# A change to a kernel

A Trainium2 kernel in Tile for eight cores. Each change is traced through the code before it is run; then its result is given, and at the end why.

## The inputs

From the reference program:

~~~python
D_MODEL = 2048
BATCH = 1
SEQ = 1024
DEPTH = 1
DEC_BATCH = 1
DEC_SEQ = 256
PAST_LEN = 128
GRID_W = 64
NA_HEADS = 8
NA_HEAD_DIM = 128
NA_WIDTH = NA_HEADS * NA_HEAD_DIM
NA_WIN_ROWS = 8
NA_WIN_COLS = 16
ML_HEADS = 4
ML_HEAD_DIM = 256
ML_WIDTH = ML_HEADS * ML_HEAD_DIM
ML_CHUNK = 64
ML_CONV_W = 5
MIX_WIDTH = NA_WIDTH + ML_WIDTH
N_GATE_COLS = 2 * 2 * ML_HEADS
PROJ_COLS = 4 * NA_WIDTH + 5 * ML_WIDTH + N_GATE_COLS
RMS_EPS = 1e-6
kernel_name = 'hymba_na2d_mlstm_bidir_encoder'
_drawn_inputs = setup_float32
def setup_float32(seed: int = 0) -> dict:
    key = jax.random.key(0)
    ks = jax.random.split(key, 12)
    nrm = jax.random.normal
    x_prompt = nrm(ks[0], (BATCH, SEQ, D_MODEL), jnp.float32)
    x_sample = nrm(ks[1], (DEC_BATCH, DEC_SEQ, D_MODEL), jnp.float32)
    ln_w = 1.0 + 0.02 * nrm(ks[2], (DEPTH, D_MODEL), jnp.float32)
    w_in = nrm(ks[3], (DEPTH, D_MODEL, PROJ_COLS), jnp.float32) * (D_MODEL ** -0.5)
    na_rpb = 0.1 * nrm(ks[4], (DEPTH, NA_HEADS, 2 * NA_WIN_ROWS - 1, 2 * NA_WIN_COLS - 1), jnp.float32)
    ml_conv_w = nrm(ks[5], (DEPTH, ML_CONV_W, 2 * ML_WIDTH), jnp.float32) * (ML_CONV_W ** -0.5)
    ml_conv_b = 0.02 * nrm(ks[6], (DEPTH, 2 * ML_WIDTH), jnp.float32)
    ig_b = 0.1 * nrm(ks[7], (DEPTH, 2, 1, ML_HEADS), jnp.float32)
    fg_b = jnp.linspace(3.0, 6.0, ML_HEADS, dtype=jnp.float32)[None, None, None, :] + 0.1 * nrm(ks[8], (DEPTH, 2, 1, ML_HEADS), jnp.float32)
    ml_gate_b = jnp.concatenate([ig_b, fg_b], axis=2)
    ml_norm_w = 1.0 + 0.02 * nrm(ks[9], (DEPTH, ML_WIDTH), jnp.float32)
    w_out = nrm(ks[10], (DEPTH, MIX_WIDTH, D_MODEL), jnp.float32) * (MIX_WIDTH ** -0.5)
    final_norm_w = 1.0 + 0.02 * nrm(ks[11], (D_MODEL,), jnp.float32)
    return {'x_prompt': x_prompt, 'x_sample': x_sample, 'ln_w': ln_w, 'w_in': w_in, 'na_rpb': na_rpb,
            'ml_conv_w': ml_conv_w, 'ml_conv_b': ml_conv_b, 'ml_gate_b': ml_gate_b, 'ml_norm_w': ml_norm_w,
            'w_out': w_out, 'final_norm_w': final_norm_w}
def setup_float32(seed=0):
    import zlib
    import numpy as np
    out = dict(_drawn_inputs(seed))
    spreads = {}
    factors = {'ln_w': 6.038, 'na_rpb': 7.48, 'ml_conv_b': 8.0, 'ml_norm_w': 8.0, 'final_norm_w': 2.903}
    for name, (base, spread) in spreads.items():
        noise = np.random.default_rng([zlib.crc32(name.encode()), seed]).standard_normal(out[name].shape)
        drawn = base * np.exp(spread * noise) if base else spread * noise
        out[name] = __import__('jax').numpy.asarray(drawn.astype(out[name].dtype))
    for name, factor in factors.items():
        out[name] = (out[name] * factor).astype(out[name].dtype)
    return out
def setup_inputs():
    return {k: jnp.asarray(v).astype(jnp.bfloat16) for k, v in setup_float32(0).items()}
~~~

## The kernel

This version passes the check below. Parts that the changes do not touch are left out, as marked.

~~~python
import math
import concourse.tile as tile
import concourse.bass as bass
from concourse import mybir
from concourse.masks import make_identity
from concourse.libnrt import PhysicalAddress, get_dma_mask_from_physical, logical_to_physical_core_id
from concourse.kernels.custom_comms.operand import DstId, remote_transfer
A = mybir.AluOpType
F = mybir.ActivationFunctionType
AX = mybir.AxisListType
bf = mybir.dt.bfloat16
f32 = mybir.dt.float32
G8 = [list(range(8))]
LN64 = math.log(64.0)
NEG = -1.0e30
TT = 1280
NCH = [(0, 512), (512, 512), (1024, 256)]
POOL = mybir.EngineType.Pool
def engines(src, dst, taken, count):
    free = get_dma_mask_from_physical(src, dst) & ~taken
    mine = [e for e in range(16) if free >> e & 1][:count]
    assert len(mine) == count
    return sum(1 << e for e in mine)
def input_shard_spec():
    return {
        "na_rpb": (None, ("core_a", "core_b", "hbm"), None, None),
        "ml_gate_b": (None, None, None, ("core_a", "core_b")),
        "ml_norm_w": (None, ("core_a", "core_b", "hbm")),
    }
def kernel(tc, ins, outs):
# ... lines 31 to 33 left out
    V, S, P, Q, T = nc.vector, nc.scalar, nc.gpsimd, nc.sync, nc.tensor
# ... lines 35 to 39 left out
    d_rs = nc.dram_tensor("d_rs", [TT], f32)
    d_g2 = nc.dram_tensor("d_g2", [2, TT], f32)
    d_rpb = nc.dram_tensor("d_rpb", [15, 128], bf)
    with tc.sbuf_pool(name="sb", bufs=1) as sb, tc.psum_pool(name="pj", bufs=8) as pj, \
            tc.manual_schedule(engines={mybir.EngineType.PE, mybir.EngineType.SP}):
        def tl(shape, dt, name, tag=None, bufs=None):
            kw = {}
            if tag is not None:
                kw["tag"] = tag
            if bufs is not None:
                kw["bufs"] = bufs
            return sb.tile(shape, dt, name=name, **kw)
        def ps_tile(name):
            return pj.tile([128, 512], f32, name=name, tag="pj")
        def tp_tile(name):
            return pj.tile([128, 512], f32, name=name, tag="pj")[:].bitcast(bf)
# ... lines 56 to 62 left out
        with nc.allow_non_contiguous_dma(reason="small"):
            S.dma_start(out=lnb[:], in_=ins["ln_w"][0].rearrange("(k p) -> p k", p=128))
        V.tensor_copy(out=lnw[:], in_=lnb[:])
# ... lines 66 to 82 left out
        with nc.allow_non_contiguous_dma(reason="gate columns"):
            Q.dma_start(out=w3a[:, :, 256:272], in_=w_in[:, :, 9216:9232])
        Q.dma_start(out=w3a[:, :, 0:128], in_=w_in[:, :, bass.ds(pid * 128 + 2048, 128)])
        idb = tl([128, 128], bf, "idb")
# ... lines 87 to 100 left out
        P.tensor_tensor(out=ss[:], in0=ss[:], in1=nhalf[:, 0:2], op=A.pow)
# ... lines 102 to 111 left out
        with nc.allow_non_contiguous_dma(reason="small"):
# ... lines 113 to 118 left out
        cw = tl([128, 2, 6], f32, "cw")
        V.tensor_copy(out=cw[:], in_=cwb[:])
        mnw = tl([128, 1], f32, "mnw")
        V.tensor_copy(out=mnw[:], in_=mnb[:])
        rsb = tl([128, TT], f32, "rsb")
        rs = tl([128, 10], f32, "rs")
        with nc.allow_non_contiguous_dma(reason="small"):
# ... lines 126 to 137 left out
        with nc.allow_non_contiguous_dma(reason="toeplitz"):
# ... lines 139 to 141 left out
        V.tensor_scalar(out=rs2[:], in0=rs[:], scalar1=0.5, scalar2=None, op0=A.mult)
# ... lines 143 to 153 left out
        rawq = rawt[:, 2560:5120].bitcast(f32)
        nq = tl([128, 2, TT], bf, "nq")
        rwn = tl([128, 2, 1286], bf, "rwn", tag="rw", bufs=1)
        P.memset(rwn[:, :, 0:2], 0.0)
        P.memset(rwn[:, :, 1026:1028], 0.0)
        P.memset(rwn[:, :, 1284:1286], 0.0)
        for i in range(2):
            for n, (o, l) in enumerate(NCH):
                po = o + (2 if n < 2 else 4)
                if n == 1:
                    V.tensor_copy(out=raw[:, i, o:o + l], in_=p1[i][n])
                else:
                    S.activation(raw[:, i, o:o + l], p1[i][n], F.Copy)
                V.tensor_tensor(out=rwn[:, i, po:po + l], in0=raw[:, i, o:o + l], in1=rsb[:, o:o + l], op=A.mult)
        for n, (o, l) in enumerate(NCH):
            if n == 1:
                V.tensor_copy(out=rawq[:, o:o + l], in_=p1[2][n])
            else:
                S.activation(rawq[:, o:o + l], p1[2][n], F.Copy)
        vv = tl([128, 10, 258], bf, "vv")
        P.memset(vv[:, :, 256:257], 1.0)
        gt = tl([128, 10, 16], f32, "gt")
        for b in range(10):
            p3 = ps_tile(f"p3_{b}")
            for k in range(16):
                T.matmul(p3[:, 0:272], lhsT=xT[:, k, b * 128:(b + 1) * 128], rhs=w3a[:, k, :], start=(k == 0), stop=(k == 15))
            S.activation(vv[:, b, 0:256], p3[:, 0:256], F.Copy, scale=rs[:, b:b + 1])
            S.activation(gt[:, b, :], p3[:, 256:272], F.Copy, scale=rs[:, b:b + 1])
        w3b = tl([128, 16, 384], bf, "w3b", tag="w1", bufs=1)
        for i, base in enumerate((7168, 8192)):
            Q.dma_start(out=w3b[:, :, i * 128:(i + 1) * 128], in_=w_in[:, :, bass.ds(pid * 128 + base, 128)])
        woa = tl([128, 6, 2048], bf, "woa")
        for k in range(6):
            Q.dma_start(out=woa[:, k, :], in_=w_out[:, k, :])
        acc = tl([128, 2, 1282], f32, "acc", tag="big", bufs=1)
        ag = tl([128, 2, TT], bf, "ag", tag="wt", bufs=1)
        qk = tl([128, 4, TT], bf, "qk", tag="qk", bufs=1)
        def conv(i, after=None):
            S.activation(acc[:, i, :], rwn[:, i, 0:1282], F.Identity, bias=cw[:, i, 5:6], scale=cw[:, i, 0:1])
            for j in range(1, 5):
                one = V.scalar_tensor_tensor(out=acc[:, i, :], in0=rwn[:, i, j:j + 1282], scalar=cw[:, i, j:j + 1], in1=acc[:, i, :],
                                             op0=A.mult, op1=A.add)
                if after is not None and j == 1:
                    tc.add_manual_dep(one.ins, after.ins.name, mybir.DependencyInfo(mybir.DependencyClass.NoSync, mybir.DependencyReason.DATA),
                                      reason="gates first")
            th = tl([128, 1282], f32, f"th{i}", tag="t5", bufs=2)
            S.activation(th[:], acc[:, i, :], F.Tanh, scale=0.5)
            V.scalar_tensor_tensor(out=ag[:, i, 0:1024], in0=th[:, 0:1024], scalar=1.0, in1=acc[:, i, 0:1024], op0=A.add, op1=A.mult)
            V.scalar_tensor_tensor(out=ag[:, i, 1024:1280], in0=th[:, 1026:1282], scalar=1.0, in1=acc[:, i, 1026:1282], op0=A.add, op1=A.mult)
        conv(0)
        V.scalar_tensor_tensor(out=nq[:, 0, :], in0=rawq, scalar=128.0 ** -0.5, in1=rsb[:], op0=A.mult, op1=A.mult)
        def nak(n):
            o, l = NCH[n]
            p2 = ps_tile(f"p2_{n}")
            for k in range(16):
                T.matmul(p2[:, 0:l], lhsT=w2[:, k, 0:128], rhs=xT[:, k, o:o + l], start=(k == 0), stop=(k == 15))
            V.tensor_tensor(out=nq[:, 1, o:o + l], in0=p2[:, 0:l], in1=rsb[:, o:o + l], op=A.mult)
        sgt = tl([128, TT], bf, "sgt")
        def s4(n):
            o, l = NCH[n]
            p4 = ps_tile(f"p4_{n}")
            for k in range(16):
                T.matmul(p4[:, 0:l], lhsT=w2[:, k, 128:256], rhs=xT[:, k, o:o + l], start=(k == 0), stop=(k == 15))
            gx = tl([128, 1282], f32, f"gx{n}", tag="t5", bufs=2)
            V.tensor_tensor(out=gx[:, 0:l], in0=p4[:, 0:l], in1=rsb[:, o:o + l], op=A.mult)
            S.activation(gx[:, 512:512 + l], gx[:, 0:l], F.Tanh, scale=0.5)
            V.scalar_tensor_tensor(out=sgt[:, o:o + l], in0=gx[:, 512:512 + l], scalar=1.0, in1=gx[:, 0:l], op0=A.add, op1=A.mult)
        mb = tl([128, 16, 64], bf, "mb")
        flip = tl([128, 128], bf, "flip", tag="mt", bufs=2)
# ... lines 223 to 225 left out
        for i in range(2):
            pf = ps_tile(f"pf{i}")
            T.matmul(pf[:], lhsT=flip[:], rhs=mr[:, i * 8:(i + 1) * 8, :].rearrange("p s c -> p (s c)"), start=True, stop=True)
            S.activation(mb[:, i * 8:(i + 1) * 8, :].rearrange("p s c -> p (s c)"), pf[:], F.Copy)
# ... lines 230 to 236 left out
        P.tensor_copy(out=mi[:], in_=mb[:, 3:12, :])
        P.memset(mi[0:64, 8:9, :], NEG)
        P.memset(mi[64:128, 0:1, :], NEG)
        oz = tl([128, 10, 128], bf, "oz")
        def ozb(b):
            p5 = ps_tile(f"p5_{b}")
            for k in range(16):
                T.matmul(p5[:, 0:256], lhsT=xT[:, k, b * 128:(b + 1) * 128], rhs=w3b[:, k, 0:256], start=(k == 0), stop=(k == 15))
            tz = tl([128, 1282], f32, f"tz{b}", tag="t5", bufs=2)
            S.activation(tz[:, 0:256], p5[:, 0:256], F.Tanh, scale=rs2[:, b:b + 1])
            V.scalar_tensor_tensor(out=tz[:, 128:256], in0=tz[:, 128:256], scalar=1.0, in1=p5[:, 128:256], op0=A.add, op1=A.mult)
            V.scalar_tensor_tensor(out=oz[:, b, :], in0=tz[:, 0:128], scalar=1.0, in1=tz[:, 128:256], op0=A.add, op1=A.mult)
        callt = tl([128, 5160], bf, "callt", tag="call", bufs=1)
        call = callt[:].rearrange("p (d c r e) -> p d c r e", d=2, c=10, r=2)
        def score(c):
            sl = slice(c * 128, (c + 1) * 128)
            pS = ps_tile(f"pS{c}")
            for r in range(2):
                T.matmul(pS[:, 0:128], lhsT=qkv[:, 1, r, sl], rhs=qkv[:, 0, r, sl], start=(r == 0), stop=(r == 1))
            V.tensor_tensor(out=wt[:, :, sl], in0=pS[:, 0:128].unsqueeze(1).to_broadcast([128, 2, 128]), in1=wt[:, :, sl], op=A.mult)
        orders = [([0, 1, 2, 3, 4, 5, 6, 7], [7, 6, 5, 4, 3, 2, 1, 0]), ([8, 9], [9, 8])]
        steps = [(d, o[st], o[st + 1], st) for seq in orders for st in range(len(seq[0]) - 1) for d, o in enumerate(seq)]
        kws, cfs = {}, {}
        def kwk(i):
            d, c, nx, st = steps[i]
            sl = slice(c * 128, (c + 1) * 128)
            pK = tp_tile(f"pK{i}")
            for r in range(2):
                T.transpose(pK[:, r * 128:(r + 1) * 128], qkv[:, 1, r, sl], idb[:])
            kw = tl([128, 256], bf, f"kw{i}", tag="kw", bufs=4)
            if d == 0:
                V.tensor_scalar(out=kw[:], in0=pK[:, 0:256], scalar1=ka[:, d, c:c + 1], scalar2=None, op0=A.mult)
            else:
                S.activation(kw[:], pK[:, 0:256], F.Copy, scale=ka[:, d, c:c + 1])
            kws[i] = kw
        def upd(i):
            d, c, nx, st = steps[i]
            kw = kws.pop(i)
            pU = ps_tile(f"pU{i}")
            for r in range(2):
                T.matmul(pU[:, r * 129:(r + 1) * 129], lhsT=kw[:, r * 128:(r + 1) * 128], rhs=vv[:, c, 128:257], start=True, stop=True)
            cf = tl([128, 258], f32, f"cf{i}", tag=f"cf{d}", bufs=2)
            if st == 0:
                V.tensor_copy(out=cf[:], in_=pU[:, 0:258])
            else:
                V.scalar_tensor_tensor(out=cf[:], in0=cfs[d][:], scalar=gdec[:, d, c:c + 1], in1=pU[:, 0:258], op0=A.mult, op1=A.add)
            cfs[d] = cf
            S.activation(call[:, d, nx].rearrange("p r e -> p (r e)"), cf[:], F.Copy)
        hsb = tl([128, 10, 128], f32, "hsb", tag="ag", bufs=1)
        hss = tl([128, 10], f32, "hss")
        firsts = [(0, 8), (7, 9)]
        def outc(c):
            sl = slice(c * 128, (c + 1) * 128)
            pN = ps_tile(f"pN{c}")
            for d in range(2):
                o = pN[:, d * 129:(d + 1) * 129]
                inter = c not in firsts[d]
                if inter:
                    for r in range(2):
                        T.matmul(o, lhsT=qs[d][:, r, sl], rhs=call[:, d, c, r, :], start=(r == 0), stop=False)
                T.matmul(o, lhsT=wt[:, d, sl], rhs=vv[:, c, 128:257], start=not inter, stop=True)
            pv = pN[:, 0:258].rearrange("p (d e) -> p d e", d=2)
            dn = tl([128, 2], f32, f"dn{c}", tag="dn", bufs=2)
            S.activation(dn[:], pv[:, :, 128], F.Abs)
            V.tensor_tensor(out=dn[:], in0=dn[:], in1=en[:, :, c], op=A.max)
            V.reciprocal(dn[:], dn[:])
            h0 = tl([128, 128], f32, f"h0{c}", tag="h0", bufs=2)
            S.activation(h0[:], pN[:, 0:128], F.Copy, scale=dn[:, 0:1])
            V.scalar_tensor_tensor(out=hsb[:, c, :], in0=pN[:, 129:257], scalar=dn[:, 1:2], in1=h0[:], op0=A.mult, op1=A.add)
            S.activation(h0[:], hsb[:, c, :], F.Square, accum_out=hss[:, c:c + 1])
        atA = tl([128, 8, 96], bf, "atA")
        atB = tl([128, 8, 64], bf, "atB")
        def na_keys(t):
            if t in (0, 1):
                return 0, 512, 7 - 2 * t
            if t in (6, 7):
                return 512, 512, 15 - 2 * t
            if t < 8:
                return (2 * t - 4) * 64, 576, None
            return 1024, 256, 7 - 2 * (t - 8)
        prs, pts = {}, {}
        def na1(t):
            k0, nk, a = na_keys(t)
            sx = tl([128, 640], f32, f"sx{t}", tag="sx", bufs=2)
            st2 = tl([128, 4], f32, f"st{t}", tag="st", bufs=3)
            halves = [(0, nk)] if nk <= 512 else [(0, 320), (320, 256)]
            for (o, l) in halves:
                pq = ps_tile(f"pq{t}_{o}")
                T.matmul(pq[:, 0:l], lhsT=nq[:, 0, t * 128:(t + 1) * 128], rhs=nq[:, 1, k0 + o:k0 + o + l], start=True, stop=True)
                bias = mi[:, o // 64:(o + l) // 64, :] if a is None else mb[:, a + o // 64:a + (o + l) // 64, :]
                V.tensor_tensor_reduce(out=sx[:, o:o + l], in0=pq[:, 0:l], in1=bias.rearrange("p r c -> p (r c)"), scale=1.0,
                                       scalar=(-3.0e38 if o == 0 else st2[:, 0:1]), op0=A.add, op1=A.max,
                                       accum_out=(st2[:, 0:1] if o == 0 else st2[:, 1:2]))
            V.tensor_scalar(out=st2[:, 2:3], in0=(st2[:, 0:1] if nk <= 512 else st2[:, 1:2]), scalar1=-1.0, scalar2=None, op0=A.mult)
            pr = tl([128, 576], bf, f"pr{t}", tag="pr", bufs=2)
            S.activation(pr[:, 0:nk], sx[:, 0:nk], F.Exp, bias=st2[:, 2:3], accum_out=st2[:, 3:4])
            V.reciprocal(st2[:, 3:4], st2[:, 3:4])
            V.tensor_scalar(out=pr[:, 0:nk], in0=pr[:, 0:nk], scalar1=st2[:, 3:4], scalar2=0.5, op0=A.mult, op1=A.mult)
            prs[t] = pr
        def na2(t):
            k0, nk, a = na_keys(t)
            pr = prs.pop(t)
            nb = (nk + 127) // 128
            ptp = tp_tile(f"ptp{t}")
            pt = tl([128, 5, 128], bf, f"pt{t}", tag="pt", bufs=2)
            for j in range(nb):
                kk = min(128, nk - j * 128)
                T.transpose(ptp[0:kk, j * 128:(j + 1) * 128], pr[:, j * 128:j * 128 + kk], idb[:])
            nf = nk // 128
            S.activation(pt[:, 0:nf, :].rearrange("p j q -> p (j q)"), ptp[:, 0:nf * 128], F.Copy)
            if nb > nf:
                V.tensor_copy(out=pt[0:64, nf, :], in_=ptp[0:64, nf * 128:nb * 128])
            pts[t] = pt
        def na3(t):
            k0, nk, a = na_keys(t)
            pt = pts.pop(t)
            nb = (nk + 127) // 128
            pa = ps_tile(f"pa{t}")
            for j in range(nb):
                kk = min(128, nk - j * 128)
                T.matmul(pa[:, 0:128], lhsT=vv[0:kk, k0 // 128 + j, 0:128], rhs=pt[0:kk, j, :], start=(j == 0), stop=(j == nb - 1))
            sg = sgt[:, t * 128:(t + 1) * 128]
            if t < 4:
                dst, w = atA[:, 2 * t:2 * t + 2, 0:64], 64
            elif t < 8:
                dst, w = atB[:, 2 * t - 8:2 * t - 6, :], 64
            else:
                dst, w = atA[:, 4 * (t - 8):4 * (t - 8) + 4, 64:96], 32
            V.tensor_tensor(out=dst, in0=pa[:, 0:128].rearrange("p (s q) -> p s q", q=w), in1=sg.rearrange("p (s q) -> p s q", q=w), op=A.mult)
        nat = [8, 9, 0, 1, 2, 3, 4, 5, 6, 7]
        oord = [3, 4, 2, 5, 1, 6, 0, 7, 8, 9]
        GX = {}
        def exchange_att():
            gall = tl([128, 2, 1286], bf, "gall", tag="rw", bufs=1)
            gfl = gall[:].rearrange("p a b -> p (a b)")
            GX["gA"] = gfl[:, 0:768].rearrange("p (s f) -> p s f", s=8)
            GX["gB"] = gfl[:, 768:1280].rearrange("p (s f) -> p s f", s=8)
            GX["gM"] = gfl[:, 1280:2560].rearrange("p (s f) -> p s f", s=8)
            for (dst, src) in ((GX["gA"], atA), (GX["gB"], atB)):
                with tc.collective(replica_groups=G8, shared_outs=[dst], sems=1) as cc:
                    (s0,) = cc.sems
                    n = cc.remote_dma_broadcast_einops(dst, src[:], remote_sem=s0, rearrange="R p S f -> S p R f")
                    cc.wait_inc(s0, n, acquire=[dst])
        W = {}
        def load_wob():
            wob = tl([128, 16, TT], bf, "wob", tag="xT", bufs=1)
            W["b"] = wob[:].rearrange("p k t -> p (k t)")
            for k in range(6):
                Q.dma_start(out=W["b"][:, k * 2048:(k + 1) * 2048], in_=w_out[:, 10 + k, :])
        def lhs(kt, h):
            if h == 0:
                return (GX["gA"][:, kt, 0:64] if kt < 8 else GX["gM"][:, kt - 8, 0:64])
            if h == 1:
                return (GX["gB"][:, kt, 0:64] if kt < 8 else GX["gM"][:, kt - 8, 64:128])
            return (GX["gA"][:, kt, 64:96] if kt < 8 else GX["gM"][:, kt - 8, 128:160])
        def wcol(kt, o, l):
            if kt < 6:
                return woa[:, kt, o:o + l]
            if kt < 8:
                return woc[:, (kt - 6) * 2048 + o:(kt - 6) * 2048 + o + l]
            if kt < 10:
                return wodv[:, (kt - 8) * 2048 + o:(kt - 8) * 2048 + o + l]
            return W["b"][:, (kt - 10) * 2048 + o:(kt - 10) * 2048 + o + l]
        pOs = {}
        def proj(h, kts):
            nn = 1 if h == 2 else 2
            w = 32 if h == 2 else 64
            nj = 128 // w
            if h not in pOs:
                pOs[h] = [ps_tile(f"pO{h}_{i}") for i in range(nn)]
            for kt in kts:
                for i in range(nn):
                    for j in range(nj):
                        T.matmul(pOs[h][i][j * w:(j + 1) * w, :], lhsT=lhs(kt, h), rhs=wcol(kt, j * nn * 512 + i * 512, 512),
                                 start=(kt == 0), stop=(kt == 15))
        nak(0)
        with hp():
            gtv = gt[:].rearrange("p b (j m) -> p j m b", m=4)
            gbf = tl([128, 4], f32, "gbf")
            S.activation(gbf[:], gbb[:], F.Copy)
            ngb = tl([128, 4], f32, "ngb")
            S.activation(ngb[:], gbb[:], F.Copy, scale=-1.0)
            ab = tl([128, 2, 10], f32, "ab")
            rl = tl([128, 2, 10], f32, "rl")
            for d in range(2):
                S.activation(ab[:, d, :].unsqueeze(1), gtv[:, 2 * d + 1, bass.ds(pida // 2, 1), :], F.Abs, bias=gbf[:, 2 * d + 1:2 * d + 2])
                S.activation(rl[:, d, :].unsqueeze(1), gtv[:, 2 * d + 1, bass.ds(pida // 2, 1), :], F.Relu, bias=ngb[:, 2 * d + 1:2 * d + 2], scale=-1.0)
            S.activation(ab[:], ab[:], F.Exp, scale=-1.0)
            S.activation(ab[:], ab[:], F.Ln, bias=1.0)
            tri = tl([128, 3, 128], f32, "tri", tag="tri", bufs=1)
            P.memset(tri[:], -1.0)
            P.affine_select(out=tri[:, 0, :], in_=tri[:, 0, :], pattern=[[1, 128]], compare_op=A.is_ge, fill=0.0, base=0, channel_multiplier=-1)
            P.affine_select(out=tri[:, 1, :], in_=tri[:, 1, :], pattern=[[-1, 128]], compare_op=A.is_ge, fill=0.0, base=0, channel_multiplier=1)
            pg = ps_tile("pg")
            for d in range(2):
                for i, x in enumerate((rl, ab)):
# ... lines 433 to 441 left out
            tot = fa[:, 1]
            V.tensor_tensor_scan(out=pre[:, 0, 1:8], data0=tot[:, 0, 0:7], data1=zr[:].to_broadcast([128, 7]), initial=0.0, op0=A.add, op1=A.add)
            V.tensor_tensor_scan(out=pre[:, 1, 0:7][:, ::-1], data0=tot[:, 1, 1:8][:, ::-1], data1=zr[:].to_broadcast([128, 7]), initial=0.0,
                                 op0=A.add, op1=A.add)
            V.tensor_copy(out=pre[:, 0, 9:10], in_=tot[:, 0, 8:9])
            V.tensor_copy(out=pre[:, 1, 8:9], in_=tot[:, 1, 9:10])
            fc = tl([128, 2, 10], f32, "fc")
            V.tensor_tensor(out=fc[:], in0=fa[:, 0], in1=pre[:], op=A.add)
            ut = tl([128, 2, 32], f32, "ut")
            P.memset(ut[:], 0.0)
            for d in range(2):
                V.scalar_tensor_tensor(out=ut[:, d, 0:10].unsqueeze(1), in0=gtv[:, 2 * d, bass.ds(pidv // 2, 1), :], scalar=gbf[:, 2 * d:2 * d + 1],
                                       in1=fc[:, d, :].unsqueeze(1), op0=A.add, op1=A.subtract)
            u = ut[:, :, 0:10]
        nak(1)
        with hp():
            pu = ps_tile("pu")
            T.transpose(pu[0:64, 0:128], ut[:].rearrange("p d b -> p (d b)"), idf[:])
            mx = tl([64, 128], f32, "mx")
            P.memset(mx[:], 0.0)
            V.tensor_tensor_scan(out=mx[0:10, :], data0=pu[0:10, 0:128], data1=zr[0:10, :].to_broadcast([10, 128]), initial=0.0, op0=A.max, op1=A.max)
            V.tensor_tensor_scan(out=mx[32:42, :][:, ::-1], data0=pu[32:42, 0:128][:, ::-1], data1=zr[32:42, :].to_broadcast([10, 128]), initial=0.0,
                                 op0=A.max, op1=A.max)
        nak(2)
        with hp():
            bcol = tl([64, 1], f32, "bcol")
            V.tensor_copy(out=bcol[0:32, :], in_=mx[0:32, 127:128])
            V.tensor_copy(out=bcol[32:64, :], in_=mx[32:64, 0:1])
            pb = ps_tile("pb")
            T.transpose(pb[0:1, 0:64], bcol[:], idf[0:64, 0:64])
            crow = tl([1, 64], f32, "crow")
            P.memset(crow[:], 0.0)
            V.tensor_tensor_scan(out=crow[:, 1:8], data0=pb[0:1, 0:7], data1=zr[0:1, :].to_broadcast([1, 7]), initial=0.0, op0=A.max, op1=A.max)
            V.tensor_tensor_scan(out=crow[:, 32:39][:, ::-1], data0=pb[0:1, 33:40][:, ::-1], data1=zr[0:1, :].to_broadcast([1, 7]), initial=0.0,
                                 op0=A.max, op1=A.max)
            V.tensor_copy(out=crow[:, 9:10], in_=pb[0:1, 8:9])
            V.tensor_copy(out=crow[:, 40:41], in_=pb[0:1, 41:42])
        na1(8)
        na1(9)
        s4(2)
        with hp():
            pc = ps_tile("pc")
            T.transpose(pc[0:64, 0:1], crow[:], idf[0:1, 0:1])
            ccol_ = tl([64, 1], f32, "ccol_")
            V.tensor_copy(out=ccol_[:], in_=pc[0:64, 0:1])
            last_gate = V.tensor_scalar(out=mx[:], in0=mx[:], scalar1=ccol_[:, 0:1], scalar2=-1.0, op0=A.max, op1=A.mult)
            for d in range(2):
                Q.dma_start(out=d_g2[d].rearrange("(b t) -> b t", t=128), in_=mx[32 * d:32 * d + 10, :])
            nm = tl([128, 2, TT], f32, "nm", tag="big", bufs=1)
            Q.dma_start(out=nm[:], in_=d_g2[:].partition_broadcast(128))
        with tc.collective(replica_groups=G8, shared_outs=[qk[:]], sems=3) as cc:
            passed = cc.remote_sem_update_broadcast(cc.sems[2]).ins
            for i in range(2):
                if i == 1:
                    conv(1, last_gate)
                for arm in tc.SwitchCoreId([POOL], n=128):
                    me = arm.pa.phys
                    taken, moves = 0, []
                    for to in (me & ~1, me | 1):
                        mask = engines(me, to, taken, 8)
                        taken |= mask
                        pa = PhysicalAddress.from_phys(to)
                        moves.append(remote_transfer(dst_ids=[DstId(rid=pa.rid, pnc=pa.pnc)], dma_engine_mask=mask, remote_sem=cc.sems[i].sem,
                                                     src=ag[:, i, :], dst=qk[:, 2 * (arm.logical % 2) + i, :]))
                    cc.remote_dma_fused(moves)
                cc.wait_inc(cc.sems[i], 16, acquire=[qk[:, i:4:2, :]])
            cc.wait_inc(cc.sems[2], passed.remote_sem_inc(), acquire=[qk[:]])
        woc = tl([128, 4352], bf, "woc", tag="w3", bufs=1)
        for k in range(2):
            Q.dma_start(out=woc[:, k * 2048:(k + 1) * 2048], in_=w_out[:, 6 + k, :])
        na1(0)
        s4(0)
        na2(8)
        na2(9)
        na3(8)
        pum = ps_tile("pum")
        T.transpose(pum[:, 0:64], mx[:], idf[0:64, 0:64])
        na1(1)
        s4(1)
        wod = tl([128, 16, 256], bf, "wod", tag="w2", bufs=1)
        wodv = wod[:].rearrange("p a b -> p (a b)")
        for k in range(2):
            Q.dma_start(out=wodv[:, k * 2048:(k + 1) * 2048], in_=w_out[:, 8 + k, :])
        na2(0)
        na3(9)
        ozb(0)
        na1(2)
        na2(1)
        na3(0)
        nmv = nm[:].rearrange("p d (b t) -> p d b t", t=128)
        en = tl([128, 2, 10], f32, "en")
        V.tensor_tensor(out=en[:], in0=pum[:, 0:64].rearrange("p (d b) -> p d b", d=2)[:, :, 0:10], in1=fc[:], op=A.subtract)
        S.activation(en[:], en[:], F.Exp)
        rr = tl([128, 2, 10], f32, "rr")
        rn = tl([128, 2, 10], f32, "rn")
        P.memset(rr[:], 0.0)
        V.tensor_copy(out=rn[:, 0, :], in_=nmv[:, 0, :, 127])
        V.tensor_copy(out=rn[:, 1, :], in_=nmv[:, 1, :, 0])
        V.tensor_copy(out=rr[:, 0, 1:8], in_=rn[:, 0, 0:7])
        V.tensor_copy(out=rr[:, 0, 9:10], in_=rn[:, 0, 8:9])
        V.tensor_copy(out=rr[:, 1, 0:7], in_=rn[:, 1, 1:8])
        V.tensor_copy(out=rr[:, 1, 8:9], in_=rn[:, 1, 9:10])
        gdec = tl([128, 2, 10], f32, "gdec")
        V.tensor_tensor(out=gdec[:], in0=rn[:], in1=rr[:], op=A.subtract)
        S.activation(gdec[:], gdec[:], F.Exp)
        ka = tl([128, 2, 10], f32, "ka")
        V.tensor_tensor(out=ka[:], in0=u, in1=rn[:], op=A.add)
        S.activation(ka[:], ka[:], F.Exp)
        rb = tl([128, 2, 10], f32, "rb")
        V.tensor_scalar(out=rb[:], in0=rr[:], scalar1=-1.0, scalar2=-LN64, op0=A.mult, op1=A.add)
        ub = tl([128, 2, 10], f32, "ub")
        V.tensor_scalar(out=ub[:], in0=u, scalar1=-LN64, scalar2=None, op0=A.add)
        qs = [tl([128, 2, TT], bf, f"qs{d}", tag=f"qs{d}", bufs=1) for d in range(2)]
        qkv = qk[:].rearrange("p (r a) t -> p a r t", a=2)
        wt = tl([128, 2, TT], bf, "wt", tag="wt", bufs=1)
        e = tl([128, 2, 1286], bf, "e", tag="rw", bufs=1)
        for d in range(2):
            sg = 1 if d == 0 else -1
            ex = tl([128, 1282], f32, f"ex{d}", tag="t5", bufs=2)
            V.tensor_tensor(out=ex[:, 0:TT].rearrange("p (b t) -> p b t", t=128), in0=nmv[:, d],
                            in1=rb[:, d, :].unsqueeze(2).to_broadcast([128, 10, 128]), op=A.add)
            S.activation(e[:, d, 0:TT], ex[:, 0:TT], F.Exp)
            V.tensor_tensor(out=nmv[:, d], in0=nmv[:, d], in1=ub[:, d, :].unsqueeze(2).to_broadcast([128, 10, 128]), op=A.add)
            P.affine_select(out=nmv[:, d], in_=nmv[:, d], pattern=[[0, 10], [sg, 128]], compare_op=A.is_ge, fill=NEG, base=0,
                            channel_multiplier=-sg)
            S.activation(wt[:, d, :], nm[:, d, :], F.Exp)
            V.tensor_tensor(out=qs[d][:], in0=qkv[:, 0], in1=e[:, d, 0:TT].unsqueeze(1).to_broadcast([128, 2, TT]), op=A.mult)
        nat = [3, 4, 5, 6, 7]
        for i in range(12):
            if i < 9:
                ozb(i + 1)
            if i < 5:
                na1(nat[i])
            if i < 6:
                na2(2 if i == 0 else nat[i - 1])
            if i < 7:
                na3(i + 1)
            if 2 <= i < 7:
                score(2 * i - 4)
                score(2 * i - 3)
            if 2 <= i < 10:
                kwk(2 * i - 4)
                kwk(2 * i - 3)
            if 3 <= i < 11:
                upd(2 * i - 6)
                upd(2 * i - 5)
            if i == 7:
                exchange_att()
            if i == 10:
                load_wob()
            if 7 <= i < 12:
                outc(oord[2 * (i - 7)])
                outc(oord[2 * (i - 7) + 1])
        xy = tl([128, 4 * TT], bf, "xy", tag="qk", bufs=1)
        xr, yn = xy[:, 0:2560], xy[:, 2560:5120]
        fw = tl([128, 2 * TT], bf, "fw", tag="wt", bufs=1)
        fnw = ins["final_norm_w"]
        for j in range(2):
            for h in range(2):
                Q.dma_start(out=xr[j * 64:(j + 1) * 64, h * 1024:(h + 1) * 1024], in_=xp[0, bass.ds(pid * 64 + h * 512, 64), j * 1024:(j + 1) * 1024])
            Q.dma_start(out=fw[j * 64:(j + 1) * 64, 0:1024], in_=fnw[j * 1024:(j + 1) * 1024].partition_broadcast(64))
        for j in range(4):
# ... lines 604 to 612 left out
        hr = tl([128, 10], f32, "hr")
        V.tensor_reduce(out=hr[:], in_=hg[:, bass.ds((pidv // 2) * 2, 2), :].rearrange("p r b -> p b r"), axis=AX.X, op=A.add)
        V.tensor_scalar(out=hr[:], in0=hr[:], scalar1=1.0 / 256, scalar2=1e-6, op0=A.mult, op1=A.add)
        P.tensor_tensor(out=hr[:], in0=hr[:], in1=nhalf[:, 0:10], op=A.pow)
        V.scalar_tensor_tensor(out=hr[:], in0=hr[:], scalar=0.25, in1=rs[:], op0=A.mult, op1=A.mult)
        memb = tl([128, 2564], f32, "memb", tag="big", bufs=1)
        mem = memb[:, 0:640].bitcast(bf).rearrange("p (s f) -> p s f", s=8)
        for b in range(10):
            mt = tl([128, 128], bf, f"mt{b}", tag="mt", bufs=2)
            V.scalar_tensor_tensor(out=mt[:], in0=hsb[:, b, :], scalar=hr[:, b:b + 1], in1=oz[:, b, :], op0=A.mult, op1=A.mult)
            pm = tp_tile(f"pm{b}")
            T.transpose(pm[:, 0:128], mt[:], idb[:])
            if b < 4:
                dst, w = mem[:, 2 * b:2 * b + 2, 0:64], 64
            elif b < 8:
                dst, w = mem[:, 2 * b - 8:2 * b - 6, 64:128], 64
            else:
                dst, w = mem[:, 4 * (b - 8):4 * (b - 8) + 4, 128:160], 32
            S.activation(dst, pm[:, 0:128].rearrange("p (s q) -> p s q", q=w), F.Copy, scale=mnw[:, 0:1])
# ... lines 632 to 638 left out
        V.tensor_tensor(out=selx[:, 0, 0:64], in0=idf[:, 0:64], in1=idf[:, 64:128], op=A.add)
        V.tensor_copy(out=selx[:, 0, 64:128], in_=selx[:, 0, 0:64])
        V.tensor_tensor(out=selx[:, 1, 0:32], in0=selx[:, 0, 0:32], in1=selx[:, 0, 32:64], op=A.add)
# ... lines 642 to 644 left out
        WID = {0: 64, 1: 64, 2: 32}
        sys_ = {}
        def resid(h):
            nn = 1 if h == 2 else 2
            yo = h * 1024
            pO = pOs[h]
            sy = tl([128, 4], f32, f"sy{h}", tag="sy", bufs=3)
            sys_[h] = sy
            for i in range(nn):
                a = yo + i * 512
                V.tensor_tensor(out=y[:, a:a + 512], in0=pO[i][:], in1=xr[:, a:a + 512], op=A.add)
                S.activation(ysq[:, i * 512:i * 512 + 512], y[:, a:a + 512], F.Square, accum_out=sy[:, i:i + 1])
        def finish(h):
            nn = 1 if h == 2 else 2
            w = WID[h]
# ... lines 660 to 662 left out
            sy = sys_[h]
            pr2 = ps_tile(f"pr2{h}")
            for i in range(nn):
                T.matmul(pr2[:, 0:1], lhsT=(sel4 if h == 2 else sel2), rhs=sy[:, i:i + 1], start=(i == 0), stop=(i == nn - 1))
            V.tensor_scalar(out=sy[:, 2:3], in0=pr2[:, 0:1], scalar1=1.0 / 2048, scalar2=1e-6, op0=A.mult, op1=A.add)
            P.tensor_tensor(out=sy[:, 3:4], in0=sy[:, 2:3], in1=nhalf[:, 0:1], op=A.pow)
            for i in range(nn):
                a = yo + i * 512
                fo = 1024 if h == 2 else i * 512
                V.scalar_tensor_tensor(out=yn[:, a:a + 512], in0=y[:, a:a + 512], scalar=sy[:, 3:4], in1=fw[:, fo:fo + 512], op0=A.mult, op1=A.mult)
            for (p, c, l, go, hh) in pieces:
                if hh != h:
# ... lines 675 to 683 left out
                for j in range(nj):
                    c0 = j * width + c - yo
                    if h == 2:
                        dst = outs[1][0, :, c0:c0 + l].rearrange("(R t) f -> t R f", t=32)
                    else:
                        dst = outs[0][0, h * 512:(h + 1) * 512, c0:c0 + l].rearrange("(R t) f -> t R f", t=64)
                    Q.dma_start(out=dst, in_=go[j * w:(j + 1) * w, :, :])
        def g512(t):
            return t.rearrange("p (r f) -> p r f", r=8)
        woaf = woa[:].rearrange("p k c -> p (k c)")
        pieces = [
            (0, 0, 512, g512(woaf[:, 0:4096]), 0),
            (1, 512, 512, g512(woaf[:, 4096:8192]), 0),
            (2, 2048, 512, g512(woaf[:, 8192:12288]), 2),
            (3, 1024, 512, g512(woc[:, 0:4096]), 1),
            (4, 1536, 256, g512(qs[0][:].rearrange("p r t -> p (r t)")[:, 0:2048]), 1),
            (5, 1792, 256, g512(qs[1][:].rearrange("p r t -> p (r t)")[:, 0:2048]), 1),
        ]
        with tc.collective(replica_groups=G8, shared_outs=[go for (_, _, _, go, _) in pieces], sems=6) as cg:
            proj(0, range(8, 16))
            resid(0)
            proj(2, range(8, 16))
            resid(2)
            proj(1, range(8, 12))
            finish(0)
            proj(1, range(12, 16))
# ... lines 710 to 713 left out
~~~

## The check

Each version is built for the chip and then run in the instruction-level simulator with its race detector on. The run must end, and the outputs must be finite and agree with the reference within bounds. A version can fail by a data race, a semaphore race, a deadlock, NaN or inf, wrong values, a read of memory that it has not written, or a refusal by the build. The simulator fills memory that was never written with NaN and refuses most reads of bytes that still belong to an earlier tile. Tile gives a tile its slot at its first write; tiles of one tag take their slots in the order in which the code first writes them, while other ready work may be reordered; a deadlock over slots is found when the kernel is built. The race detector takes semaphore waits and drains, with what follows from them, as order. Queue order serves between TensorE's matmuls and transposes, except in the row-tile case below; on another engine it does not order a compute instruction's write after an earlier compute instruction's read, whatever the distance. It also counts as data races, when nothing orders them, two engines on one PSUM bank and 32-partition quadrant, reads included; two matmuls from different row tiles of one tiling mode into one bank and quadrant; and two Pool instructions in which different Q7 cores both read or both write the same 16 partitions, the cores being counted from each operand's start partition. A wait on an engine's compute instruction covers its earlier compute instructions. Most reads of SBUF or PSUM bytes last written under another tensor's name are refused, padding included.

## Change 1, to the kernel above

~~~diff
--- before.py
+++ after.py
@@ -185,22 +185,31 @@
         woa = tl([128, 6, 2048], bf, "woa")
         for k in range(6):
             Q.dma_start(out=woa[:, k, :], in_=w_out[:, k, :])
-        acc = tl([128, 2, 1282], f32, "acc", tag="big", bufs=1)
         ag = tl([128, 2, TT], bf, "ag", tag="wt", bufs=1)
         qk = tl([128, 4, TT], bf, "qk", tag="qk", bufs=1)
-        def conv(i, after=None):
-            S.activation(acc[:, i, :], rwn[:, i, 0:1282], F.Identity, bias=cw[:, i, 5:6], scale=cw[:, i, 0:1])
+        def silu2(i, acc):
+            th = tl([128, 1282], f32, f"th{i}", tag="t5", bufs=2)
+            S.activation(th[:], acc[:], F.Tanh, scale=0.5)
+            V.scalar_tensor_tensor(out=ag[:, i, 0:1024], in0=th[:, 0:1024], scalar=1.0, in1=acc[:, 0:1024], op0=A.add, op1=A.mult)
+            V.scalar_tensor_tensor(out=ag[:, i, 1024:1280], in0=th[:, 1026:1282], scalar=1.0, in1=acc[:, 1026:1282], op0=A.add, op1=A.mult)
+        def conv_q():
+            acc = tl([128, 1282], f32, "acc0", tag="qs0", bufs=1)
+            S.activation(acc[:], rwn[:, 0, 0:1282], F.Identity, bias=cw[:, 0, 5:6], scale=cw[:, 0, 0:1])
             for j in range(1, 5):
-                one = V.scalar_tensor_tensor(out=acc[:, i, :], in0=rwn[:, i, j:j + 1282], scalar=cw[:, i, j:j + 1], in1=acc[:, i, :],
-                                             op0=A.mult, op1=A.add)
-                if after is not None and j == 1:
-                    tc.add_manual_dep(one.ins, after.ins.name, mybir.DependencyInfo(mybir.DependencyClass.NoSync, mybir.DependencyReason.DATA),
-                                      reason="gates first")
-            th = tl([128, 1282], f32, f"th{i}", tag="t5", bufs=2)
-            S.activation(th[:], acc[:, i, :], F.Tanh, scale=0.5)
-            V.scalar_tensor_tensor(out=ag[:, i, 0:1024], in0=th[:, 0:1024], scalar=1.0, in1=acc[:, i, 0:1024], op0=A.add, op1=A.mult)
-            V.scalar_tensor_tensor(out=ag[:, i, 1024:1280], in0=th[:, 1026:1282], scalar=1.0, in1=acc[:, i, 1026:1282], op0=A.add, op1=A.mult)
-        conv(0)
+                V.scalar_tensor_tensor(out=acc[:], in0=rwn[:, 0, j:j + 1282], scalar=cw[:, 0, j:j + 1], in1=acc[:], op0=A.mult, op1=A.add)
+            silu2(0, acc)
+        def conv_k():
+            dg = tl([128, 5, 128], bf, "dg", tag="sx", bufs=2)
+            for j in range(5):
+                V.tensor_scalar(out=dg[:, j, :], in0=idb[:], scalar1=cw[:, 1, j:j + 1], scalar2=None, op0=A.mult)
+            acc = tl([128, 1282], f32, "acc1", tag="qs1", bufs=1)
+            for (o, l) in ((0, 428), (428, 428), (856, 426)):
+                pcv = ps_tile(f"pcv{o}")
+                for j in range(5):
+                    T.matmul(pcv[:, 0:l], lhsT=dg[:, j, :], rhs=rwn[:, 1, o + j:o + j + l], start=(j == 0), stop=(j == 4))
+                S.activation(acc[:, o:o + l], pcv[:, 0:l], F.Identity, bias=cw[:, 1, 5:6])
+            silu2(1, acc)
+        conv_q()
         V.scalar_tensor_tensor(out=nq[:, 0, :], in0=rawq, scalar=128.0 ** -0.5, in1=rsb[:], op0=A.mult, op1=A.mult)
         def nak(n):
             o, l = NCH[n]
@@ -300,7 +309,7 @@
             S.activation(dn[:], pv[:, :, 128], F.Abs)
             V.tensor_tensor(out=dn[:], in0=dn[:], in1=en[:, :, c], op=A.max)
             V.reciprocal(dn[:], dn[:])
-            h0 = tl([128, 128], f32, f"h0{c}", tag="h0", bufs=2)
+            h0 = tl([128, 128], f32, f"h0{c}", tag="sx", bufs=2)
             S.activation(h0[:], pN[:, 0:128], F.Copy, scale=dn[:, 0:1])
             V.scalar_tensor_tensor(out=hsb[:, c, :], in0=pN[:, 129:257], scalar=dn[:, 1:2], in1=h0[:], op0=A.mult, op1=A.add)
             S.activation(h0[:], hsb[:, c, :], F.Square, accum_out=hss[:, c:c + 1])
@@ -328,7 +337,7 @@
                                        scalar=(-3.0e38 if o == 0 else st2[:, 0:1]), op0=A.add, op1=A.max,
                                        accum_out=(st2[:, 0:1] if o == 0 else st2[:, 1:2]))
             V.tensor_scalar(out=st2[:, 2:3], in0=(st2[:, 0:1] if nk <= 512 else st2[:, 1:2]), scalar1=-1.0, scalar2=None, op0=A.mult)
-            pr = tl([128, 576], bf, f"pr{t}", tag="pr", bufs=2)
+            pr = tl([128, 576], bf, f"pr{t}", tag="pr", bufs=3)
             S.activation(pr[:, 0:nk], sx[:, 0:nk], F.Exp, bias=st2[:, 2:3], accum_out=st2[:, 3:4])
             V.reciprocal(st2[:, 3:4], st2[:, 3:4])
             V.tensor_scalar(out=pr[:, 0:nk], in0=pr[:, 0:nk], scalar1=st2[:, 3:4], scalar2=0.5, op0=A.mult, op1=A.mult)
@@ -410,6 +419,7 @@
                         T.matmul(pOs[h][i][j * w:(j + 1) * w, :], lhsT=lhs(kt, h), rhs=wcol(kt, j * nn * 512 + i * 512, 512),
                                  start=(kt == 0), stop=(kt == 15))
         nak(0)
+        nak(1)
         with hp():
             gtv = gt[:].rearrange("p b (j m) -> p j m b", m=4)
             gbf = tl([128, 4], f32, "gbf")
@@ -453,7 +463,8 @@
                 V.scalar_tensor_tensor(out=ut[:, d, 0:10].unsqueeze(1), in0=gtv[:, 2 * d, bass.ds(pidv // 2, 1), :], scalar=gbf[:, 2 * d:2 * d + 1],
                                        in1=fc[:, d, :].unsqueeze(1), op0=A.add, op1=A.subtract)
             u = ut[:, :, 0:10]
-        nak(1)
+        nak(2)
+        s4(2)
         with hp():
             pu = ps_tile("pu")
             T.transpose(pu[0:64, 0:128], ut[:].rearrange("p d b -> p (d b)"), idf[:])
@@ -462,7 +473,10 @@
             V.tensor_tensor_scan(out=mx[0:10, :], data0=pu[0:10, 0:128], data1=zr[0:10, :].to_broadcast([10, 128]), initial=0.0, op0=A.max, op1=A.max)
             V.tensor_tensor_scan(out=mx[32:42, :][:, ::-1], data0=pu[32:42, 0:128][:, ::-1], data1=zr[32:42, :].to_broadcast([10, 128]), initial=0.0,
                                  op0=A.max, op1=A.max)
-        nak(2)
+        conv_k()
+        na1(8)
+        na1(9)
+        s4(0)
         with hp():
             bcol = tl([64, 1], f32, "bcol")
             V.tensor_copy(out=bcol[0:32, :], in_=mx[0:32, 127:128])
@@ -476,15 +490,15 @@
                                  op0=A.max, op1=A.max)
             V.tensor_copy(out=crow[:, 9:10], in_=pb[0:1, 8:9])
             V.tensor_copy(out=crow[:, 40:41], in_=pb[0:1, 41:42])
-        na1(8)
-        na1(9)
-        s4(2)
+        na1(0)
+        na2(8)
+        ozb(0)
         with hp():
             pc = ps_tile("pc")
             T.transpose(pc[0:64, 0:1], crow[:], idf[0:1, 0:1])
             ccol_ = tl([64, 1], f32, "ccol_")
             V.tensor_copy(out=ccol_[:], in_=pc[0:64, 0:1])
-            last_gate = V.tensor_scalar(out=mx[:], in0=mx[:], scalar1=ccol_[:, 0:1], scalar2=-1.0, op0=A.max, op1=A.mult)
+            V.tensor_scalar(out=mx[:], in0=mx[:], scalar1=ccol_[:, 0:1], scalar2=-1.0, op0=A.max, op1=A.mult)
             for d in range(2):
                 Q.dma_start(out=d_g2[d].rearrange("(b t) -> b t", t=128), in_=mx[32 * d:32 * d + 10, :])
             nm = tl([128, 2, TT], f32, "nm", tag="big", bufs=1)
@@ -492,8 +506,6 @@
         with tc.collective(replica_groups=G8, shared_outs=[qk[:]], sems=3) as cc:
             passed = cc.remote_sem_update_broadcast(cc.sems[2]).ins
             for i in range(2):
-                if i == 1:
-                    conv(1, last_gate)
                 for arm in tc.SwitchCoreId([POOL], n=128):
                     me = arm.pa.phys
                     taken, moves = 0, []
@@ -509,23 +521,21 @@
         woc = tl([128, 4352], bf, "woc", tag="w3", bufs=1)
         for k in range(2):
             Q.dma_start(out=woc[:, k * 2048:(k + 1) * 2048], in_=w_out[:, 6 + k, :])
-        na1(0)
-        s4(0)
-        na2(8)
+        na1(1)
         na2(9)
         na3(8)
+        s4(1)
         pum = ps_tile("pum")
         T.transpose(pum[:, 0:64], mx[:], idf[0:64, 0:64])
-        na1(1)
-        s4(1)
         wod = tl([128, 16, 256], bf, "wod", tag="w2", bufs=1)
         wodv = wod[:].rearrange("p a b -> p (a b)")
         for k in range(2):
             Q.dma_start(out=wodv[:, k * 2048:(k + 1) * 2048], in_=w_out[:, 8 + k, :])
+        na1(2)
         na2(0)
         na3(9)
-        ozb(0)
-        na1(2)
+        ozb(1)
+        na1(3)
         na2(1)
         na3(0)
         nmv = nm[:].rearrange("p d (b t) -> p d b t", t=128)
@@ -551,7 +561,10 @@
         V.tensor_scalar(out=rb[:], in0=rr[:], scalar1=-1.0, scalar2=-LN64, op0=A.mult, op1=A.add)
         ub = tl([128, 2, 10], f32, "ub")
         V.tensor_scalar(out=ub[:], in0=u, scalar1=-LN64, scalar2=None, op0=A.add)
-        qs = [tl([128, 2, TT], bf, f"qs{d}", tag=f"qs{d}", bufs=1) for d in range(2)]
+        qst = [tl([128, 2, 1282], bf, f"qs{d}", tag=f"qs{d}", bufs=1) for d in range(2)]
+        qs = [q[:, :, 0:TT] for q in qst]
+        for q in qst:
+            P.memset(q[:, :, TT:1282], 0.0)
         qkv = qk[:].rearrange("p (r a) t -> p a r t", a=2)
         wt = tl([128, 2, TT], bf, "wt", tag="wt", bufs=1)
         e = tl([128, 2, 1286], bf, "e", tag="rw", bufs=1)
@@ -561,37 +574,36 @@
             V.tensor_tensor(out=ex[:, 0:TT].rearrange("p (b t) -> p b t", t=128), in0=nmv[:, d],
                             in1=rb[:, d, :].unsqueeze(2).to_broadcast([128, 10, 128]), op=A.add)
             S.activation(e[:, d, 0:TT], ex[:, 0:TT], F.Exp)
-            V.tensor_tensor(out=nmv[:, d], in0=nmv[:, d], in1=ub[:, d, :].unsqueeze(2).to_broadcast([128, 10, 128]), op=A.add)
+            P.tensor_tensor(out=nmv[:, d], in0=nmv[:, d], in1=ub[:, d, :].unsqueeze(2).to_broadcast([128, 10, 128]), op=A.add)
             P.affine_select(out=nmv[:, d], in_=nmv[:, d], pattern=[[0, 10], [sg, 128]], compare_op=A.is_ge, fill=NEG, base=0,
                             channel_multiplier=-sg)
             S.activation(wt[:, d, :], nm[:, d, :], F.Exp)
-            V.tensor_tensor(out=qs[d][:], in0=qkv[:, 0], in1=e[:, d, 0:TT].unsqueeze(1).to_broadcast([128, 2, TT]), op=A.mult)
-        nat = [3, 4, 5, 6, 7]
-        for i in range(12):
-            if i < 9:
-                ozb(i + 1)
-            if i < 5:
-                na1(nat[i])
+            V.tensor_tensor(out=qs[d], in0=qkv[:, 0], in1=e[:, d, 0:TT].unsqueeze(1).to_broadcast([128, 2, TT]), op=A.mult)
+        for i in range(11):
+            if i < 8:
+                ozb(i + 2)
+            if i < 4:
+                na1(i + 4)
             if i < 6:
-                na2(2 if i == 0 else nat[i - 1])
+                na2(i + 2)
             if i < 7:
                 na3(i + 1)
-            if 2 <= i < 7:
-                score(2 * i - 4)
-                score(2 * i - 3)
+            if i < 5:
+                score(2 * i)
+                score(2 * i + 1)
+            if 1 <= i < 9:
+                kwk(2 * i - 2)
+                kwk(2 * i - 1)
             if 2 <= i < 10:
-                kwk(2 * i - 4)
-                kwk(2 * i - 3)
-            if 3 <= i < 11:
-                upd(2 * i - 6)
-                upd(2 * i - 5)
+                upd(2 * i - 4)
+                upd(2 * i - 3)
             if i == 7:
                 exchange_att()
-            if i == 10:
+            if i == 8:
                 load_wob()
-            if 7 <= i < 12:
-                outc(oord[2 * (i - 7)])
-                outc(oord[2 * (i - 7) + 1])
+            if 6 <= i < 11:
+                outc(oord[2 * (i - 6)])
+                outc(oord[2 * (i - 6) + 1])
         xy = tl([128, 4 * TT], bf, "xy", tag="qk", bufs=1)
         xr, yn = xy[:, 0:2560], xy[:, 2560:5120]
         fw = tl([128, 2 * TT], bf, "fw", tag="wt", bufs=1)
@@ -690,14 +702,16 @@
                     Q.dma_start(out=dst, in_=go[j * w:(j + 1) * w, :, :])
         def g512(t):
             return t.rearrange("p (r f) -> p r f", r=8)
+        def qh(d):
+            return g512(qst[d][:].rearrange("p r t -> p (r t)")[:, 0:2048])
         woaf = woa[:].rearrange("p k c -> p (k c)")
         pieces = [
             (0, 0, 512, g512(woaf[:, 0:4096]), 0),
             (1, 512, 512, g512(woaf[:, 4096:8192]), 0),
             (2, 2048, 512, g512(woaf[:, 8192:12288]), 2),
             (3, 1024, 512, g512(woc[:, 0:4096]), 1),
-            (4, 1536, 256, g512(qs[0][:].rearrange("p r t -> p (r t)")[:, 0:2048]), 1),
-            (5, 1792, 256, g512(qs[1][:].rearrange("p r t -> p (r t)")[:, 0:2048]), 1),
+            (4, 1536, 256, qh(0), 1),
+            (5, 1792, 256, qh(1), 1),
         ]
         with tc.collective(replica_groups=G8, shared_outs=[go for (_, _, _, go, _) in pieces], sems=6) as cg:
             proj(0, range(8, 16))
~~~

### Trace

1. The hunks in order.
 - Conv: `acc` (tag `big`) goes. `conv_q` uses `acc0` in tag `qs0`. `conv_k` uses `dg` in tag `sx`, three `pcv` banks and `acc1` in tag `qs1`. `silu2` holds the shared tail (`th`, tag `t5`).
 - `h0` moves from its own tag to `sx`.
 - Tag `pr` goes from 2 to 3 bufs.
 - `nak`, `s4`, `na1`, `na2`, `ozb` calls move up; `conv(1, last_gate)` leaves the collective, and its manual dep goes.
 - `qs0`/`qs1` become `qst` tiles [128,2,1282], `qs` the views 0:1280, with Pool memsets of the pads.
 - One `nmv` add moves from Vector to Pool.
 - The main loop has 11 trips with new indices; `load_wob` comes at trip 8.
 - `pieces` 4 and 5 go through `qh`.

2. Does the matmul convolution compute the same thing? `dg[:, j, :]` is `idb` scaled per partition by `cw[:, 1, j]`, so lhsT.T @ rhs gives w_j[m]·rwn[m, o+j+n]. Five matmuls per bank run `start=(j == 0), stop=(j == 4)`. Lengths 428+428+426 = 1282 fill `acc1`, and 428 fp32 fit a bank. The last read is 856+4+426 = 1286, the tile's end. The bytes of `rwn` come from the memsets 0:2, 1026:1028, 1284:1286 and the products 2:1026 and 1028:1284, so all are written. The bias comes once, from column 5 of `cw`. A bf16 `dg` costs at most one rounding of a weight whose input is bf16. The product is equal up to rounding.

3. Are the operands legal? `dg` is a Vector write to SBUF with a [128,1] scalar. The PSUM evacuation is a ScalarE read into fp32 SBUF. Pool's new `tensor_tensor` touches `nmv` and `ub`, both SBUF; the Trainium skill's GPSIMD page bars only PSUM there. Its `affine_select` neighbour covers the same partitions from start 0, so no two different Q7 cores meet on the same 16 partitions. Tile orders Vector's earlier `ex` read against Pool's write. This is legal.

4. Can tag `qs0`/`qs1` jam? The order is `acc0`, then `qs0`; `acc1`, then `qs1`. `acc0` is last read by `silu2` on tile `ag`, long before the `P.memset(q[:, :, TT:1282], 0.0)` that takes the slot. Sizes match: 1282·4 = 5128 and 2·1282·2 = 5128 bytes. No jam.

5. Who writes the bytes `qh` covers? Flattened 0:2048 is row 0's 0:1282 and row 1's 0:766. Row 0's pads 1280:1282 would have kept `acc0` bytes, but the memset writes them under the name `qs0`; the rest is written by `V.tensor_tensor(out=qs[d], ...)`. Part of `finish` is left out, but the range holds no foreign bytes before it.

6. Tag `sx`, 2 slots: `dg`, `sx8`, `sx9`, `sx0`, … `sx7`, then the `h0` tiles. `sx9` needs `dg` released, whose readers are the `conv_k` matmuls, earlier on the manual PE stream than `na1(9)`. `h0` first appears in trip 6, and `na1(7)` is in trip 3. `h0` reads only what it wrote (128 columns). This order holds.

7. Tag `pr`, 3 slots: `na1(8)`, `na1(9)`, `na1(0)` fill them before `na2(8)`. `na1(1)` takes `pr8`'s slot after `na2(8)`; `na1(2)` follows `na2(9)`; `na1(3)` follows `na2(0)`; in trip 0 `na1(4)` follows `na2(1)`; in trip 3 `na1(7)` follows `na2(4)`. With two slots `na1(0)` would have blocked; three close it. Tag `pt`: `pt0` follows `na3(8)`, `pt1` follows `na3(9)`, and in trip i `pt(i+2)` takes `pt(i)`'s slot, read by `na3(i)` one trip earlier. It fits.

8. Tag `t5`: `th0`, `gx2`, `th1`, `gx0`, `tz0`, `gx1`, `tz1`, `ex0`, `ex1`, `tz2`… Each producer on PE (`s4(2)`, `conv_k`, `s4(0)`, `ozb(0)`, `s4(1)`, `ozb(1)`) comes in that order. No cycle.

9. PSUM: eight rotating slots. The new `pcv` tiles are evacuated by ScalarE needing only `acc1`. `pum` lives until `en`, which needs `fc` and `mx`, neither from a later PE instruction. Tile keeps bank accesses of two engines apart.

10. Are early calls fed? `na1(8)` comes after `nak(0..2)`. `na3(8)` and `na3(9)` read `sgt` 1024:1280 from `s4(2)`; `na3(0)` has `s4(0)`; `na3(4)` has `s4(1)`. `ozb` runs 0, 1, then 2 to 9. `wod` in tag `w2` is loaded after `s4(1)`, the last `w2` reader. All are fed.

11. Main loop. There are 16 steps. `kwk(2i-2), kwk(2i-1)` for i = 1..8 covers 0..15; `upd(2i-4), upd(2i-3)` for i = 2..9 covers 0..15. Four `kw` are live at trip 2, and tag `kw` has four bufs. Trip 6: `outc(3)` and `outc(4)`, with `upd` done to step 9 (st 4), so direction 0 reaches chunk 5 and direction 1 chunk 2. Trip 7: chunks 2 and 5, present. Trip 8: chunks 1 and 6 need st 5, done. Trip 9: 0 and 7 need st 6, steps 12 and 13, done in trip 8. Trip 10: 8 and 9 need steps 14 and 15, done in trip 9. Scores end at trip 4. Every read chunk is written.

12. `load_wob` at trip 8 takes tag `xT`; its last PE reader is `ozb(9)` in trip 7. `exchange_att` at trip 7 comes after `na3(7)` in trip 6, and `e` (tag `rw`) is read only by the `qs` products. SP does not block anything earlier.

13. The collective: does removing `conv(1, last_gate)` drop a needed wait? The dep was NoSync with the reason "gates first", a scheduling preference. `ag[:, 1, :]` is now written before the collective, and the transfer's `src=ag[:, i, :]` still depends on it through Tile. Increments and the `16` waited for are untouched, so no semaphore changes meaning.

14. Space: `pr` +1152, `h0` −1024, `qs0`/`qs1` +8 bytes each before padding. Growth is about 200 bytes; the total cannot be formed because declarations are left out.

15. No fault was found. The riskiest new access is `qh` over the padded, formerly fp32 `qs0`/`qs1` bytes, closed by `P.memset(q[:, :, TT:1282], 0.0)`. The remaining doubt is the small growth in space and the left-out part of `finish`. The forecast is that the version passes.

Verdict before the run: it passes the check (chance of passing: 83 in 100).

### Result

The version passed the check.

## Why change 1 passed

A near version read memory that it had not written, or went out of bounds:

~~~text
concourse.bass_interp.WorkerFailure: Worker process crashed during simulation: 2 (exit code 1), 3 (exit code 1), 4 (exit code 1), 6 (exit code 1), 7 (exit code 1), 8 (exit code 1)
Worker 2 raised RuntimeError: Attempt to read data for sbuf tensor qs0_1317 (id: 105) accessed memory that's potentially conflicting with
- acc0_614 (line 51, id: 39)
(The other workers' errors are in this exception's `raised`, and on stderr.)
~~~

From that version to this one:

~~~diff
--- before.py
+++ after.py
@@ -564,4 +564,6 @@
         qst = [tl([128, 2, 1282], bf, f"qs{d}", tag=f"qs{d}", bufs=1) for d in range(2)]
         qs = [q[:, :, 0:TT] for q in qst]
+        for q in qst:
+            P.memset(q[:, :, TT:1282], 0.0)
         qkv = qk[:].rearrange("p (r a) t -> p a r t", a=2)
         wt = tl([128, 2, TT], bf, "wt", tag="wt", bufs=1)
~~~

The easiest place to break is the reuse of tags `qs0` and `qs1`. `acc0` and `acc1` are fp32 [128, 1282], 5128 bytes per partition. The `qst` tiles are bf16 [128, 2, 1282], also 5128 bytes, in the same slots. The product writes only `q[:, :, 0:TT]`, so without a further write elements 1280:1282 of each row keep `acc` bytes.

`qh` flattens the tile and takes 0:2048: row 0 entire (1282) and row 1's first 766. It therefore crosses row 0's elements 1280:1282. The other printed reads of `qs[d]` stay within 0:1280.

`P.memset(q[:, :, TT:1282], 0.0)` writes those bytes under the new name first. The near version differs only by lacking that loop, and its message says a read for `qs0_1317` touched memory conflicting with `acc0_614`. The deciding rule comes from the check and the message: most reads of bytes last written under another tensor's name are refused, padding included. The message does not name the reading instruction; likely it is a read through `qh(0)`, since that is the only printed view crossing the pad. Part of `finish` is left out. Only `qs0` is named; the same fault for `qs1` was not run alone.

The trace in hindsight. The forecast was right. Step 5 decided it: it found row 0's 1280:1282 inside the flattened range and the memset that writes them, and the near version's run confirms that these bytes would otherwise still belong to `acc0`. Step 4's byte count holds: 1282·4 and 2·1282·2 are both 5128. One aside in step 7 is false if it means a jam: "With two slots `na1(0)` would have blocked". The version before the change already calls `na1(8)`, `na1(9)` and `na1(0)` ahead of `na2(8)` with two `pr` bufs, and it passes. With two slots the write of `pr0` only waits for the transposes of `na2(8)`, which do not depend on it, so the third buf is not what keeps the order from jamming there. Step 5 leaned on the part of `finish` that is left out. Step 14 could not form the space total. The result settles both doubts for the build and the simulator; nothing was run on a chip.

To carry over. When a tile takes over another tile's slot and its rows gain pad columns, list every flattened view of it and check that each pad element the view crosses is written under the new name before the first read.
